# A change to a kernel

A Trainium2 kernel in raw Bass. Each change is traced through the code before it is run; then its result is given, and at the end why.

## The inputs

From the reference program:

~~~python
D_MODEL = 1024
BATCH = 1
SEQ = 512
DEPTH = 2
A_HEADS = 4
A_HEAD_DIM = 64
A_WIDTH = A_HEADS * 2 * A_HEAD_DIM
Q_BLOCK = 128
B_WIDTH = 512
B_GROUPS = 4
B_GROUP_DIM = B_WIDTH // B_GROUPS
B_CHUNK = 128
C_HEADS = 8
C_HEAD_DIM = 64
C_WIDTH = C_HEADS * C_HEAD_DIM
C_PATTERNS = ((128, 1), (512, 4), (2048, 16))
C_BLOCK = 128
N_BRANCH = 3
BRANCH_WIDTH = 512
IN_COLS = 4 * A_WIDTH + 3 * B_WIDTH + 4 * C_WIDTH + N_BRANCH * D_MODEL
ROPE_THETA = 500000.0
ROPE_FRAC = 4
EPS = 1e-6
HEAD_DIM = 64
GROUP_HEADS = 4
GROUP_WIDTH = GROUP_HEADS * HEAD_DIM
N_GROUPS = 4
MIX_WIDTH = N_GROUPS * GROUP_WIDTH
BLOCK = 128
NEG_INF = -1e30
FOX_H = GROUP_HEADS
FOX_BIAS_INIT = 3.0
MLA_H = GROUP_HEADS
MLA_Q_RANK = D_MODEL // 4
MLA_KV_RANK = D_MODEL // 8
MLA_NOPE = HEAD_DIM
MLA_ROPE = HEAD_DIM // 2
MLA_V = HEAD_DIM
ROPE_THETA_2 = 10000.0
SB_H = GROUP_HEADS
SWA_H = GROUP_HEADS
SWA_KV_H = 2
WINDOW = 128
D_FF = ((8 * D_MODEL + 767) // 768) * 256
ALPHA = (2.0 * DEPTH) ** 0.25
def setup_inputs(seed=0):
    out = dict(first_inputs(seed))
    for name, value in second_inputs(seed + 1).items():
        if name != "x":
            out[name + "_2"] = value
    return out
def setup_inputs(seed=0):
    import zlib
    import numpy as np
    out = dict(_drawn_inputs(seed))
    spreads = {}
    factors = {'lam_k1': 2.705,
     'lam_q2': 2.928,
     'subln_g': 3.949,
     'sgu_ln_g': 7.19,
     'sgu_ln_b': 8.0,
     'fox_b_f_2': 64.0,
     'mla_g_q_2': 8.0,
     'mla_g_kv_2': 7.242,
     'swa_sinks_2': 7.216,
     'mix_g_2': 5.257}
    for name, (base, spread) in spreads.items():
        noise = np.random.default_rng([zlib.crc32(name.encode()), seed]).standard_normal(out[name].shape)
        drawn = base * np.exp(spread * noise) if base else spread * noise
        out[name] = __import__('jax').numpy.asarray(drawn.astype(out[name].dtype))
    for name, factor in factors.items():
        out[name] = (out[name] * factor).astype(out[name].dtype)
    return out
~~~

## The kernel

This version passes the check below. Parts that the changes do not touch are left out, as marked.

~~~python
import math
from contextlib import ExitStack
import concourse.bass as bass
from concourse import mybir
F32 = mybir.dt.float32
F32R = mybir.dt.float32r
I32 = mybir.dt.int32
ALU = mybir.AluOpType
ACT = mybir.ActivationFunctionType
AX = mybir.AxisListType
DEPTH = 2
SEQ = 512
D = 1024
P = 128
NB = SEQ // P
# ... lines 16 to 20 left out
LN_EPS = 1e-5
ALPHA = (2.0 * DEPTH) ** 0.25
NEG = -(2.0 ** 100)
HD = 64
# ... lines 25 to 31 left out
N_ATT = 8
N_A = 4
# ... lines 34 to 41 left out
MIX_TILES = ((len(B2_TILES) + 1) // 2, len(B2_TILES) // 2)
FF_PARTS = (12, 10)
FF_FIRST = (0, FF_PARTS[0])
# ... lines 45 to 56 left out
C_SEL = 7 * P
# ... lines 58 to 76 left out
    def wait(self, value=None):
        self.eng.wait_ge(self.sem, self.n if value is None else value)
# ... lines 79 to 98 left out
def program(nc, x_in, pos_in, const_in, mask_in, swa_in, rope2_in, col_in, w_in, row1_in,
            row2_in, out):
    ctx = ExitStack()
    with ctx:
# ... lines 103 to 105 left out
        def sb(name, shape, dt=F32, at=None):
# ... lines 107 to 128 left out
        mult = sb("mult", [P, SEQ])
# ... lines 130 to 141 left out
        pn = [sb(f"pn{i}", [P, SEQ]) for i in range(2)]
        pT = [sb(f"pT{i}", [P, SEQ]) for i in range(2)]
        sz = [sb(f"sz{i}", [P, SEQ]) for i in range(2)]
        z_t = sb("z_t", [P, SEQ])
# ... lines 146 to 154 left out
        small = sb("small", [P, 64])
# ... lines 156 to 173 left out
        cq_t = [sb(f"cq_t{i}", [P, SEQ], at=addr[name]) for i, name in enumerate(("mult", "vs0"))]
        qr_t = sb("qr_t", [P, SEQ], at=addr["act_hi"] + 11 * 4 * SEQ)
# ... lines 176 to 191 left out
        ps = [ctx.enter_context(nc.psum_tensor(f"bank{i}", [P, SEQ], F32)) for i in range(8)]
        PT, S, T, R, O = ps[0:2], ps[2:4], ps[4:6], ps[6], ps[7]
        TOK = ps[2:6]
        sel_r = sb("sel_r", [P, 4 * P], F32R, at=addr["const"] + 4 * C_SEL)
        cum_r = sb("cum_r", [P, SEQ], F32R, at=addr["ext2"])
# ... lines 197 to 211 left out
        ident = const[:, C_IDENT:C_IDENT + P]
# ... lines 213 to 263 left out
        scores_ready = sem("scores_ready")
# ... lines 265 to 267 left out
        t_ready = sem("t_ready")
        t_out = sem("t_out")
# ... lines 270 to 363 left out
        FIRST_ADD = (0, 1, 2, 6)
# ... lines 365 to 395 left out
        def entry_hi(act, e, tb, halves=(0, 1)):
            for half in halves:
                act.wait_ge(xt_ready, place(e, tb, half))
                nc.scalar.activation(block_of(h_hi, half, tb), by_k(entry_banks(e, tb)[half]), ACT.Copy).then_inc(xt_hi, 1)
# ... lines 400 to 405 left out
        def rms(st, e, tb):
            st.wait(st(nc.scalar.activation(junk[:, :], x[:, tb, :], ACT.Square, accum_out=small[:, 56 + tb:57 + tb])))
            st.wait(st(nc.scalar.activation(small[:, 60 + tb:61 + tb], small[:, 56 + tb:57 + tb], ACT.Ln, scale=1.0 / D, bias=EPS)))
            nc.scalar.activation(small[:, tb:tb + 1], small[:, 60 + tb:61 + tb], ACT.Exp, scale=-0.5).then_inc(rms_ready, 1)
# ... lines 410 to 414 left out
        def ln_stat(act, st, i, tb):
            act.wait_ge(ln_centre, NB * i + tb + 1)
            st.wait(st(nc.scalar.activation(junk[:, :], x[:, tb, :], ACT.Square, bias=small[:, 52 + tb:53 + tb],
                                            accum_out=small[:, 16 + tb:17 + tb])))
            st.wait(st(nc.scalar.activation(small[:, 20 + tb:21 + tb], small[:, 16 + tb:17 + tb], ACT.Ln,
                                            scale=1.0 / D, bias=LN_EPS)))
# ... lines 421 to 441 left out
        def tile_part(pe, n, b, before, ks, kt=KD, mov=None, at=0, done=unit_done):
# ... lines 443 to 452 left out
            if kt - 1 in ks:
                last.then_inc(done, 1)
# ... lines 455 to 474 left out
        def tok_block(n, j, tb, kts, st_hi, st_lo, banks=TOK):
# ... lines 476 to 482 left out
        def tok_unit(pe, n0, j, units, kts, st_hi, st_lo, before, banks=TOK):
# ... lines 484 to 495 left out
        def tok_group_by_block(pe, n0, units, kts, st_hi, st_lo, before, operand, after, banks=TOK):
# ... lines 497 to 501 left out
        def tok_rest_by_block(pe, n0, units, kts, st_hi, st_lo, after, banks=TOK):
# ... lines 503 to 561 left out
        def masked_max(bank, mask, to, low):
            return nc.vector.tensor_tensor_reduce(out=to, in0=bank, in1=mask, scale=-1.0, scalar=3.0e38,
                                                  op0=ALU.add, op1=ALU.min, accum_out=low)
# ... lines 565 to 568 left out
        SWA, MLA, SB, FOX = range(4)
        KIND = (SWA, SWA, MLA, MLA, SB, SB, FOX, FOX)
# ... lines 571 to 577 left out
        STEPS = NB * N_ATT
        PARTS, ENDS = {}, {}
        queue = [(name, k) for name in B2_TILES[3:] for k in range(B2_KT.get(name, KD))]
        for step in range(STEPS):
# ... lines 582 to 596 left out
        LATE = {0: "wv", 2: "cq", 4: "ckv", 7: "uv0", 10: "uv1", 11: "e1", 14: "sv0", 18: "sv1", 19: "e3",
# ... lines 598 to 602 left out
        STACK = 3 * 32
        qr_two, kr_two = [act_hi[:, 4 + j, :] for j in range(4)], act_lo[:, 4, :]
# ... lines 605 to 611 left out
        assert sum(signal is small_done for signal, _ in DONE.values()) == TOTAL2["small_done"]
        vw_t = ext[3][:, :].rearrange("p (b c) -> p b c", c=P)
        DEST = {"wq0": wq_t[0], "wq1": wq_t[1], "wk": wk_t, "ckv": ckv_t, "cq0": cq_t[0], "cq1": cq_t[1],
# ... lines 615 to 625 left out
        def v_of(a):
            return vw_t if KIND[a] == SWA else vs[a % 2]
        def head_of(a, m):
            i = a % 2
            return i + 2 * m if KIND[a] == SWA else 2 * i + m
        def first_key(a, qb):
            return max(0, qb - 1) * P if KIND[a] == SWA else 0
        def u_of(a, qb, m):
            return 8 * SOFTMAX[a] + 2 * qb + m
        def w_of(a, j):
            return 8 * (a - SB0) + 2 * j
        def banks(a, qb):
            if KIND[a] == SB:
                return (S, T)[qb % 2]
            return PT if a == N_ATT - 1 and qb % 2 == 0 else S
        def probs_at(a, qb):
            return sz if KIND[a] == FOX and qb % 2 else prob
        def sb_weights_at(j):
            return pT if j % 2 else (z_t, qr_t)
        def softplus_at(j):
            return pn if j % 2 else (rope_a, ext[3])
        def sums_of(a, j):
            return 6 * (a - SB0) + 2 * j
        WO_BANKS = ((*PT, S[0], R), (*T, O, S[1]))
        LAST_BANKS = tuple((S[c], T[c], S[c], T[c]) for c in range(2))
        TAIL = STEPS - NB - 1
# ... lines 652 to 657 stand in the diff
            return step >= 0 and KIND[step // NB] == SB
        mla_scale = (HD + HD // 2) ** -0.5
        def sync_program(sp):
            def load(n):
# ... lines 662 to 664 left out
                if n in KR_UNITS:
                    raw = raw_w[r % RAW][:, :].rearrange("p (k c) -> p k c", c=P)
                    gates = stored_at(n) - KR_AT + GATES_AT
                    for unit, cols in ((stored_at(n), slice(32, P)), (gates, slice(0, 32))):
# ... lines 669 to 710 left out
            def place1(at, n):
                for f in range(N_ATT):
                    for which, tile in enumerate("qk"):
                        if head_unit(tile, f) == n:
                            sp.wait_ge(qk_ready, at(qk_ready, 2 * f + which + 1))
                            for m in range(2):
                                own, other = slice(HD * m, HD * m + HD), slice(HD * (1 - m), HD * (2 - m))
                                dst = (k_two if which else q_two)[f % 2][m]
                                src = dst if which else q_lo
                                sp.dma_start(dst[other, :].bitcast(F32), src[own, :].bitcast(F32)).then_inc(qk_placed, 16)
                                if which:
                                    lo = k_lo[f % 2][m]
                                    sp.dma_start(lo[other, :].bitcast(F32), lo[own, :].bitcast(F32)).then_inc(qk_placed, 16)
            def exchange2(at, n):
                for which, (name, tile) in enumerate((("kr", "kr"), ("qr", "uqr"))):
                    if WHERE[tile][0] == n:
# ... lines 727 to 729 left out
                        if which:
                            sp.wait_ge(qk_ready, at(qk_ready, 1))
                            sp.dma_start(z_t[0:32, :], z_t[32:64, :]).then_inc(key_placed, 16)
            def place2(at, n):
                for i in range(2):
                    if WHERE["uqr"][0] + 1 + i == n:
                        sp.wait_ge(rope_split, at(rope_split, 1 + i))
                        if i:
                            sp.dma_start(kr_two[0:32, :].bitcast(F32), kr_two[32:64, :].bitcast(F32)).then_inc(stack_placed[0], 16)
# ... lines 739 to 794 left out
        def cast_extra(act, e):
            for i in range(2):
# ... lines 797 to 799 left out
                nc.scalar.activation(hi_of(u), raw_of(u), ACT.Copy).then_inc(extra_cast, 1)
# ... lines 801 to 807 left out
        def cast_to(act, n):
            for u in range(cast_units[0], min(n, UNITS - 1) + 1):
# ... lines 810 to 813 left out
                elif u in TURN:
                    act.wait_ge(raw_loaded[TURN[u] % RAW], 16 * loaded_parts(u))
                    nc.scalar.activation(hi_of(u), raw_of(u), ACT.Copy).then_inc(hi_cast, 1)
# ... lines 817 to 827 left out
        def gain_sums(pe, layer):
            pe.wait_ge(gain_diag_ready, layer + 1)
            diag = gain_diag[layer][:, :, :].rearrange("p k c -> p (k c)")
            for c in range(2):
                nc.tensor.matmul(T[c][:, :], ones_r[:, :].bitcast(F32) if layer else ones, diag[:, SEQ * c:SEQ * (c + 1)], start=True, stop=True).then_inc(gain_summed, 1)
        def gain_copies(act, layer):
            for c in range(2):
                act.wait_ge(gain_summed, 2 * layer + c + 1)
                nc.scalar.activation(gain_row[:, SEQ * c:SEQ * (c + 1)], T[c][:, :], ACT.Copy).then_inc(gain_ready, 1)
# ... lines 837 to 844 left out
        def tensor_block1(pe, layer):
# ... lines 846 to 923 left out
            def scores(a, qb):
                u, nk = 8 * a + 2 * qb, (qb + 1) * P
                i, bank, block_q = a % 2, banks1(a, qb), slice(qb * P, (qb + 1) * P)
# ... lines 927 to 935 left out
                for m in range(2):
                    nc.tensor.matmul(bank[m][:, 0:nk], q_two[i][m][:, block_q], k_lo[i][m][:, 0:nk], start=False, stop=True) \
                      .then_inc(scores_ready, 1)
            def transposes(a, qb):
                pe.wait_ge(probs_normed, at(probs_normed, 4 * a + qb + 1))
                for m in range(1 if a < N_A else 2):
                    i = ti1(a, qb, m)
                    if i >= 2:
                        pe.wait_ge(t_out, at(t_out, i - 1))
                    for b in range(qb + 1):
                        last = nc.tensor.transpose(T[i % 2][:, b * P:(b + 1) * P], pn[m][:, b * P:(b + 1) * P], ident)
                    last.then_inc(t_ready, 1)
            def pv(a, qb):
# ... lines 949 to 953 left out
                for m, b in head_block_order(1 if a < N_A else 2, range(qb + 1), a == LAST):
                    if b == 0:
                        pe.wait_ge(t_out, at(t_out, ti1(a, qb, m) + 1))
                    rows = slice(0, P) if a < N_A else slice(HD * m, HD * m + HD)
# ... lines 958 to 961 left out
            def fill(a, qb, half):
                if fill_of(a, qb):
                    tile1(head_unit(*fill_of(a, qb)), half)
# ... lines 965 to 1044 left out
        def scalar_block1(act, st, layer):
# ... lines 1046 to 1123 left out
            def raw_copy(tile, f):
# ... lines 1125 to 1132 left out
                nc.scalar.activation(raw_t[tile == "k"][:, :], PT[n % 2][:, :], ACT.Copy,
                                     scale=HD ** -0.5 if tile == "q" else 1.0).then_inc(tile_out[n % 2], 1)
# ... lines 1135 to 1158 left out
            def softmax_exp(a, qb, m):
                u, nk = 8 * a + 2 * qb + m, (qb + 1) * P
                act.wait_ge(max_ready, at(max_ready, u + 1))
                nc.scalar.activation(prob[m][:, 0:nk], prob[m][:, 0:nk], ACT.Exp, scale=-1.0,
                                     bias=small[:, 24 + 2 * qb + m:25 + 2 * qb + m],
                                     accum_out=small[:, 32 + 2 * qb + m:33 + 2 * qb + m]).then_inc(probs_ready, 1)
            def pT_copy(a, qb):
                for m in range(1 if a < N_A else 2):
                    i = ti1(a, qb, m)
                    act.wait_ge(t_ready, at(t_ready, i + 1))
                    w = 4 * a + qb - (1 if a < N_A else 0)
                    if a == N_A and qb == 0:
                        w = 4 * a
                    if w > 0:
                        act.wait_ge(pv_done, at(pv_done, w))
                    nc.scalar.activation(pT[i % 2][:, 0:(qb + 1) * P], T[i % 2][:, 0:(qb + 1) * P], ACT.Copy) \
                      .then_inc(t_out, 1)
# ... lines 1176 to 1228 left out
        def first_entry(dve, e, n, lam_dots):
            def gain_copy(c):
                dve.wait_ge(gain_summed, c + 1)
                nc.vector.tensor_copy(gain_row[:, SEQ * c:SEQ * (c + 1)], T[c][:, :]).then_inc(gain_ready, 1)
# ... lines 1233 to 1259 left out
        def vector_block1(dve, st, layer):
# ... lines 1261 to 1345 left out
            for g in range(4):
# ... lines 1347 to 1355 left out
                bias = rowp[:, 2 * SEQ + g * P:2 * SEQ + (g + 1) * P].unsqueeze(1).to_broadcast([P, NB, P])
                nc.vector.tensor_tensor(rope_a[:, :].rearrange("p (c t) -> p c t", c=NB),
                                        R[:, :].rearrange("p (c t) -> p c t", c=NB), bias, ALU.add).then_inc(r_out, 1)
# ... lines 1359 to 1368 left out
            def rotate(tile, f):
# ... lines 1370 to 1382 left out
                if which:
                    for m in range(2):
                        own = slice(HD * m, HD * m + HD)
# ... lines 1386 to 1393 left out
            def row_max(a, qb, m):
                u, nk = 8 * a + 2 * qb + m, (qb + 1) * P
                dve.wait_ge(scores_ready, at(scores_ready, u + 1))
# ... lines 1397 to 1405 left out
            def normalise(a, qb):
                nk = (qb + 1) * P
# ... lines 1408 to 1410 left out
                if a or qb:
                    dve.wait_ge(t_ready, at(t_ready, ti1(a, qb - 1, 1) + 1 if qb else ti1(a - 1, 3, 1) + 1))
                if a < N_A:
                    st.wait(st(nc.vector.tensor_scalar(small[:, 41:42], small[:, 41:42], small[:, 8:9], None, ALU.mult)))
                    st.wait(st(nc.vector.tensor_scalar(prob[1][:, 0:nk], prob[1][:, 0:nk], small[:, 41:42], None, ALU.mult)))
# ... lines 1416 to 1418 left out
                else:
                    st.wait(st(nc.vector.tensor_scalar(pn[0][:, 0:nk], prob[0][:, 0:nk], small[:, 40:41], None, ALU.mult)))
# ... lines 1421 to 1471 left out
            for mm in range(KD):
                if mm == 0 and layer + 1 < DEPTH:
                    gain_diagonal(dve, layer + 1)
                for i in range(3):
                    done = before1(B1_GATE) + 3 * mm + i + 1
                    dve.wait_ge(tile_out[0], at(tile_out[0], done))
# ... lines 1478 to 1480 left out
                    dve.wait_ge(tile_out[1], at(tile_out[1], done))
# ... lines 1482 to 1495 left out
        def tensor_block2(pe, layer):
            at, n0, e, ff = Counts(names, DEPTH + layer), first_unit(DEPTH + layer), ENTRY2[layer], ENTRY_FF[layer]
            def part(name, ks):
# ... lines 1499 to 1503 left out
                done = at(tile_out[t % 2], t // 2)
# ... lines 1505 to 1511 left out
            def v_transpose(name):
                tile_wait(name)
                r_free(name)
                for b in range(NB):
                    last = nc.tensor.transpose(R[:, b * P:(b + 1) * P], DEST[name][:, b * P:(b + 1) * P], ident)
                last.then_inc(r_ready, 1)
            def sum_squares(name, squares):
                pe.wait_ge(sq_ready, at(sq_ready, SQUARES[name]))
                r_free(name)
                bank = S[1] if name == "e7" else R
                if name[0] == "e":
                    nc.tensor.matmul(bank[:, :], ones_r[:, :], sq_hi[:, :], start=True, stop=False)
                    last = nc.tensor.matmul(bank[:, :], ones_r[:, :], sq_lo[:, :], start=False, stop=True)
                else:
                    last = nc.tensor.matmul(bank[:, :], ones_r[:, :].bitcast(F32), squares[:, :], start=True, stop=True)
                last.then_inc(r_ready, 1)
            def operands_wait(a):
                tile_wait(q_name(a))
                tile_wait(k_name(a))
                if KIND[a] == FOX:
                    pe.wait_ge(gate_ready, at(gate_ready, 1))
                elif KIND[a] == MLA:
# ... lines 1534 to 1539 stand in the diff
                        return
                    if w == 0:
                        pe.wait_ge(max_ready, at(max_ready, u_of(SB0 - 1, NB - 1, 1) + 1))
                    elif w == 2:
                        pe.wait_ge(t_out, at(t_out, u_of(SB0 - 1, NB - 1, 1) + 1))
# ... lines 1545 to 1550 left out
                elif a == N_ATT - 1:
                    pe.wait_ge(max_ready, at(max_ready, u_of(*step_before(a, qb, 2), m) + 1))
                elif a or qb:
                    pe.wait_ge(max_ready, at(max_ready, u_of(*step_before(a, qb), m) + 1))
            def scores(a, qb):
                kind, k0, k1 = KIND[a], first_key(a, qb), (qb + 1) * P
                nk, block_q = k1 - k0, slice(qb * P, (qb + 1) * P)
# ... lines 1558 to 1592 stand in the diff
                if a:
                    pe.wait_ge(o_out, at(o_out, a))
# ... lines 1595 to 1607 stand in the diff
                if j == 0:
                    operands_wait(a)
                bank_wait(a, j, 0)
                q, k, S = DEST[q_name(a)], DEST[k_name(a)], banks(a, j)
                for m in range(2):
                    rows = slice(HD * m, HD * m + HD)
                    nc.tensor.matmul(S[m][:, lo:SEQ], k[rows, lo:lo + P], q[rows, lo:SEQ], start=True, stop=True) \
                      .then_inc(sb_scores, 1)
            def sb_between(a, j):
                lo, w, S = (NB - 1 - j) * P, w_of(a, j), banks(a, j)
                for m in range(2):
                    if j == 0:
                        pe.wait_ge(sb_soft, at(sb_soft, w + m + 1))
                        nc.tensor.matmul(S[m][:, lo:SEQ], neg_tri_r.bitcast(F32), softplus_at(j)[m][:, lo:SEQ], start=False, stop=True,
# ... lines 1622 to 1625 left out
                    for part in (sp_high[i], sp_low[i]):
                        nc.tensor.matmul(S[m][:, lo:SEQ], neg_tri_r, part[:, lo:SEQ], start=False, stop=True, skip_group_check=True)
                    pe.wait_ge(sb_sum, at(sb_sum, sums_of(a, j - 1) + m + 1))
                    for part in (sum_high[m], sum_low[m]):
                        last = nc.tensor.matmul(S[m][:, lo + P:SEQ], neg_ones_r, part[:, lo + P:SEQ],
                                                start=False, stop=True, skip_group_check=True)
                    last.then_inc(sb_cum, 1)
            def sb_pv(a, j):
# ... lines 1634 to 1637 left out
                for m in range(2):
                    rows = slice(HD * m, HD * m + HD)
# ... lines 1640 to 1642 left out
            def step_scores(step):
                (sb_scores_of if is_sb(step) else scores)(*divmod(step, NB))
            def between(step):
                if is_sb(step):
                    sb_between(*divmod(step, NB))
                else:
                    probs_transpose(*divmod(step, NB), 0)
                    probs_transpose(*divmod(step, NB), 1)
            def weighted_v(step):
                (sb_pv if is_sb(step) else pv)(*divmod(step, NB))
            def fill(step, half):
                for name in dict.fromkeys(name for name, k in PARTS[step, half]):
                    part(name, [k for other, k in PARTS[step, half] if other == name])
            def late_work(name):
                if name == "cq":
                    sum_squares(name, sz[0])
                elif name == "ckv":
                    sum_squares(name, z_t)
                elif name[0] == "e":
                    sum_squares(name, nrm)
                else:
                    v_transpose(name)
            def out_block(j, tb):
                return tok_block(n0 + B2_WO + j, j, tb, KD, act_hi, act_lo, WO_BANKS[0])
# ... lines 1667 to 1684 stand in the diff
                    j = OUT_FILL[step]
                    split_wait(pe, n0 + B2_WO + j)
                    pe.wait_ge(y_ready, at(y_ready, 4))
                    pe.wait_ge(r_out, at(r_out, R2["fv1"] + 1))
                    out_block(j, NB - 1)
                if step and not beside:
                    between(step - 1)
# ... lines 1692 to 1697 stand in the diff
            out_block(0, 0)
            weighted_v(STEPS - 2)
            out_block(0, 1)
            between(STEPS - 1)
# ... lines 1702 to 1705 left out
            weighted_v(STEPS - 1)
# ... lines 1707 to 1733 left out
            def gate_up(first, tiles, units):
                for j in range(first, first + tiles):
                    done = [tiles_before + j for tiles_before in MIX_TILES]
# ... lines 1737 to 1785 left out
        def scalar_block2(act, st, layer):
# ... lines 1787 to 1809 left out
            def tile_copy(name):
# ... lines 1811 to 1816 left out
                scale = 1.0
                if name[1] == "q" and name[0] != "c":
                    scale = mla_scale if name[0] == "u" else HD ** -0.5
                nc.scalar.activation(DEST[name][:, :], PT[t % 2][:, :], ACT.Copy, scale=scale) \
                  .then_inc(tile_out[t % 2], 1)
            def v_copy(name):
# ... lines 1823 to 1827 left out
                nc.scalar.activation(dst, R[:, :].rearrange("p (b c) -> p b c", c=P), ACT.Copy).then_inc(r_out, 1)
            def rstd(name, dst, width):
                act.wait_ge(r_ready, at(r_ready, R2[name] + 1))
                nc.scalar.activation(dst[:, :], (S[1] if name == "e7" else R)[:, :], ACT.Ln, scale=1.0 / width, bias=EPS).then_inc(r_out, 1)
                act.wait_ge(r_out, at(r_out, R2[name] + 1))
                nc.scalar.activation(dst[:, :], dst[:, :], ACT.Exp, scale=-0.5).then_inc(rs_ready, 1)
            def output_copy(a):
                act.wait_ge(pv_done, at(pv_done, 4 * a + 4))
                if a in (2, 3, 4, 5):
                    act.wait_ge(y_ready, at(y_ready, a - 1))
                nc.scalar.activation(OUT_AT[a][:, :], O[:, :], ACT.Copy).then_inc(o_out, 1)
                if a % 2:
                    act.wait_ge(o_out, at(o_out, a + 1))
                    if a == N_ATT - 1:
                        act.wait_ge(y_ready, at(y_ready, 6))
                    st(nc.scalar.activation(nrm[:, :], OUT_AT[a - 1][:, :], ACT.Square))
# ... lines 1844 to 1863 stand in the diff
                    el = prob[m][:, lo:SEQ]
                    act.wait_ge(sb_masked, at(sb_masked, w + m + 1))
                    if w == 0:
                        act.wait_ge(probs_normed, at(probs_normed, NB * SB0))
                    else:
                        act.wait_ge(sb_soft, at(sb_soft, w + m - 1))
                    st.wait(st(nc.scalar.activation(el, banks(a, j)[m][:, lo:SEQ], ACT.Abs)))
                    st.wait(st(nc.scalar.activation(el, el, ACT.Exp, scale=-1.0)))
                    nc.scalar.activation(el, el, ACT.Ln, bias=1.0).then_inc(sb_ln, 1)
            def sb_weights(a, j):
                lo, w = (NB - 1 - j) * P, w_of(a, j)
                for m in range(2):
                    act.wait_ge(sb_cum, at(sb_cum, w + m + 1))
                    act.wait_ge(pv_done, at(pv_done, NB * a + j - 1))
                    nc.scalar.activation(sb_weights_at(j)[m][:, lo:SEQ], banks(a, j)[m][:, lo:SEQ], ACT.Exp) \
# ... lines 1879 to 1888 left out
            def gate_log():
# ... lines 1890 to 1892 left out
                st.wait(st(nc.scalar.activation(el, el, ACT.Exp, scale=-1.0)))
                nc.scalar.activation(el, el, ACT.Ln, bias=1.0).then_inc(gate_ln, 1)
# ... lines 1895 to 1903 left out
            for step in range(STEPS):
# ... lines 1905 to 1912 left out
                elif late == "ckv":
                    rstd("ckv", z_t, P)
# ... lines 1915 to 1918 left out
                if LATE.get(step) == "ckv":
                    latent_squares(("ckv",), (z_t,))
# ... lines 1921 to 1928 left out
                    softmax_exp(a, qb, 1)
                if LATE.get(step) == "cq":
                    latent_squares(("cq0", "cq1"), sz)
                if step != FILL_FIRST:
# ... lines 1933 to 1944 stand in the diff
            pT_copy(N_ATT - 1, NB - 1)
            cast_to(act, n0 + B2_WO + 3)
            output_copy(N_ATT - 1)
            cast_to(act, n0 + B2_WO + 4)
# ... lines 1949 to 1958 left out
            def silu(units, first, j):
                done = [tiles_before + first for tiles_before in MIX_TILES]
                act.wait_ge(unit_done, units + 2 * j + 1)
                act.wait_ge(tile_out[1], at(tile_out[1], done[1] + j))
                nc.scalar.activation(nrm[:, :], PT[0][:, :], ACT.Silu).then_inc(tile_out[0], 1)
            def cast_seven(h, ks):
                for k in ks:
                    q, p = divmod(k, PAIRS)
# ... lines 1967 to 1974 left out
                    nc.scalar.activation(hi_slot(turn), seven_source(q, p, down_raw, sum_raw), ACT.Copy).then_inc(seven_cast, 1)
            def cast_last(i):
                n = n0 + B2_LAST + i
                act.wait_ge(last_loaded[i], 16 * (layer + 1))
                nc.scalar.activation(hi_of(n), raw_of(n), ACT.Copy).then_inc(last_cast, 1)
# ... lines 1980 to 1995 left out
        def ln_entry(dve, st, e, i, n, residual):
            split_to(dve, n)
            dve.wait_ge(ln_rows_loaded, 16 * (i + 1))
            for tb in range(NB):
                residual(tb)
                gained = ln_gain(st, i, tb)
                if tb == NB - 1:
                    st.wait(gained)
                    for c in range(2):
                        ln_scale(dve, i, tb, slice(SEQ * c, SEQ * (c + 1))).then_inc(norm_in, 1)
# ... lines 2006 to 2016 left out
        def residual_sum(dve, before, n_end, c, scale, tb, sums, banks=TOK):
# ... lines 2018 to 2020 left out
            nc.vector.scalar_tensor_tensor(out=x[:, tb, cols], in0=x[:, tb, cols], scalar=scale,
                                           in1=banks[tb][:, :], op0=ALU.mult, op1=ALU.add, **acc).then_inc(tok_out, 1)
        def centre(dve, done, tb):
            dve.wait_ge(tok_out, done)
# ... lines 2025 to 2035 left out
        def vector_block2(dve, st, layer):
# ... lines 2037 to 2048 left out
            if layer == 0:
                dve.wait_ge(sel_loaded, 16)
                st(nc.vector.tensor_copy(sel_r[:, :], const[:, C_SEL:C_SEL + 4 * P]))
# ... lines 2052 to 2054 left out
            st(nc.vector.memset(rope_b[0:32, :], 0.0))
            for h in range(4):
                st(nc.vector.tensor_scalar(small[:, 48 + h:49 + h], colp[:, P2_SINK + h:P2_SINK + h + 1], -1.0, None, ALU.mult))
            st.wait()
            def row_max(a, qb, m):
                u, c = u_of(a, qb, m), 2 * qb + m
                nm = small[:, 24 + c:25 + c]
                nk = (qb + 1) * P - first_key(a, qb)
                dve.wait_ge(scores_ready, at(scores_ready, u + 1))
                if u >= 2:
                    dve.wait_ge(probs_normed, at(probs_normed, u // 2 - (KIND[a] == FOX and not is_sb(NB * a + qb - 1))))
                if (a, qb) == (SB0 + 2, 0):
                    dve.wait_ge(sb_low, at(sb_low, TOTAL2["sb_low"]))
# ... lines 2068 to 2074 stand in the diff
                st.wait(st(top_))
# ... lines 2076 to 2082 stand in the diff
                    dve.wait_ge(probs_normed, at(probs_normed, u // 2))
# ... lines 2084 to 2095 stand in the diff
                rot = rot2[name]
                st(nc.vector.tensor_tensor(rope_a[:, :], raw_t[buf][:, :], cos[:, :], ALU.mult))
                st.wait(st(nc.vector.tensor_tensor(rot[:, :], rot[:, :], sin[:, :], ALU.mult)))
                nc.vector.tensor_tensor(dst[:, :], rope_a[:, :], rot[:, :], ALU.add).then_inc(qk_ready, 1)
            def split_key():
                high, low = slice(32, 64), slice(64, 96)
                st(nc.vector.tensor_copy(kr_two[high, :], z_t[high, :]))
                st.wait(st(nc.vector.tensor_copy(kr_two[low, :], z_t[low, :])))
                nc.vector.tensor_tensor(kr_two[low, :], z_t[low, :], kr_two[low, :].bitcast(F32), ALU.subtract).then_inc(rope_split, 1)
            def split_query():
                st.wait(st(nc.vector.tensor_copy(qr_hi[:, :], qr_t[:, :])))
                nc.vector.tensor_tensor(qr_lo[:, :], qr_t[:, :], qr_hi[:, :].bitcast(F32), ALU.subtract).then_inc(rope_split, 1)
# ... lines 2108 to 2125 left out
            def gate_sums():
# ... lines 2127 to 2132 left out
                st.wait(st(nc.vector.tensor_scalar(cum_r[:, :], cos[:, :], 0.0, None, ALU.mult)))
                st.wait(st(nc.vector.tensor_copy(cum_r[0:4, :], cum)))
                nc.vector.tensor_tensor(cum_r[32:36, :], cum, cum_r[0:4, :].bitcast(F32), ALU.subtract) \
                  .then_inc(gate_ready, 1)
            def sb_mask(a, j):
                own, w = slice((NB - 1 - j) * P, (NB - j) * P), w_of(a, j)
                for m in range(2):
                    dve.wait_ge(sb_scores, at(sb_scores, w + m + 1))
                    bank = banks(a, j)[m][:, own]
                    nc.vector.tensor_tensor(bank, bank, sbmask[:, :], ALU.add).then_inc(sb_masked, 1)
            def sb_softplus_sum(a, j):
# ... lines 2144 to 2146 left out
                elif w == 2:
                    dve.wait_ge(t_ready, at(t_ready, u_of(SB0 - 1, NB - 1, 1) + 1))
# ... lines 2149 to 2284 left out
            def product(units, first, j, out):
                done = [tiles_before + first for tiles_before in MIX_TILES]
                dve.wait_ge(tile_out[0], at(tile_out[0], done[0] + j + 1))
                dve.wait_ge(unit_done, units + 2 * j + 2)
                nc.vector.tensor_tensor(out, nrm[:, :], PT[1][:, :], ALU.mult).then_inc(tile_out[1], 1)
                dve.wait_ge(tile_out[1], at(tile_out[1], done[1] + j + 1))
# ... lines 2291 to 2334 left out
            def add_product(h, q):
                bank, (rows, half, sign) = SEVEN[q][1], ADDED_TO[q]
                scale = ALPHA if h == 0 and q in FIRST_ADD else 1.0
# ... lines 2338 to 2369 left out
        with nc.Block() as block:
# ... lines 2371 to 2393 left out
            def _(dve):
# ... lines 2395 to 2410 left out
                for c in range(2):
                    ln_scale(dve, i, NB - 1, slice(c * SEQ, (c + 1) * SEQ)).then_inc(final_ready, 1)
# ... lines 2413 to 2443 left out
def _block2_units(np, w_in, w_uq, w_ukv, w_o, w_gate, w_up, w_down):
# ... lines 2445 to 2461 left out
        units.append(np.concatenate(parts, axis=1))
# ... lines 2463 to 2465 left out
    for hf in range(2):
        for j in range(FF_FIRST[hf], FF_FIRST[hf] + FF_PARTS[hf]):
            units += [_t_unit(np, w_gate[:, P * j:P * j + P]), _t_unit(np, w_up[:, P * j:P * j + P])]
        rows = w_down[FF_FIRST[hf] * P:(FF_FIRST[hf] + FF_PARTS[hf]) * P]
# ... lines 2470 to 2483 left out
    for at, width, half in ((C_ROPE1, HD, HD // 8), (C_ROPE2, 32, 16)):
# ... lines 2485 to 2512 left out
def kernel(**inputs):
# ... lines 2514 to 2522 left out
    rows = lambda v: np.broadcast_to(v.reshape(1, -1), (P, v.size))
# ... lines 2524 to 2542 left out
        row2.append(np.stack([np.concatenate([rows(v) for v in pair], axis=1) for pair in pairs]))
# ... lines 2544 to 2557 left out
~~~

## The check

Each version is built for the chip and then run in the instruction-level simulator with its race detector on. The run must end, and the outputs must be finite and agree with the reference within bounds. A version can fail by a data race, a semaphore race, a deadlock, NaN or inf, wrong values, a read of memory that it has not written, or a refusal by the build. The simulator fills memory that was never written with NaN and refuses most reads of bytes that still belong to an earlier tile. The race detector takes semaphore waits and drains, with what follows from them, as order. Queue order serves between TensorE's matmuls and transposes, except in the row-tile case below; on another engine it does not order a compute instruction's write after an earlier compute instruction's read, whatever the distance. It also counts as data races, when nothing orders them, two engines on one PSUM bank and 32-partition quadrant, reads included; two matmuls from different row tiles of one tiling mode into one bank and quadrant; and two Pool instructions in which different Q7 cores both read or both write the same 16 partitions, the cores being counted from each operand's start partition. A wait on an engine's compute instruction covers its earlier compute instructions. Most reads of SBUF or PSUM bytes last written under another tensor's name are refused, padding included.

## Change 1, to the kernel above

~~~diff
--- before.py
+++ after.py
@@ -652,6 +652,20 @@
         assert not any(PARTS[step, half] for step in range(TAIL, STEPS) for half in range(2))
         OUT_FILL = {TAIL + 2: 0, TAIL + 3: 1}
         OUT_AT = (ext[0], ext[1], ext[0], ext[1], ext[0], ext[1], ext[3], rope_a)
+        TOGETHER = ((0, 0), (0, 2), (1, 0), (1, 2), (2, 0), (3, 0), (6, 0))
+        GROUPS = []
+        for step in range(STEPS):
+            a, qb = divmod(step, NB)
+            if (a, qb - 1) in TOGETHER:
+                GROUPS[-1] += (step,)
+            else:
+                GROUPS.append((step,))
+        GROUP_AT = {group[0]: i for i, group in enumerate(GROUPS)}
+        def second(a, qb):
+            return (a, qb - 1) in TOGETHER
+        def columns(a, qb):
+            at = qb * P - first_key(a, qb - 1) if second(a, qb) else 0
+            return slice(at, at + (qb + 1) * P - first_key(a, qb))
         def step_before(a, qb, steps=1):
             return divmod(NB * a + qb - steps, NB) if NB * a + qb >= steps else None
         def is_sb(step):
@@ -1534,6 +1548,8 @@
                     pe.wait_ge(qk_ready, at(qk_ready, 2))
                     pe.wait_ge(key_placed, at(key_placed, 16))
             def bank_wait(a, qb, m):
+                if second(a, qb):
+                    return
                 if KIND[a] == SB:
                     w = w_of(a, qb)
                     if m:
@@ -1558,35 +1574,35 @@
                 if qb == 0:
                     operands_wait(a)
                 q, k = DEST[q_name(a)], DEST[k_name(a)]
-                S = banks(a, qb)
+                S = [bank[:, columns(a, qb)] for bank in banks(a, qb)]
                 for m in range(2):
                     bank_wait(a, qb, m)
                     rows = slice(HD * m, HD * m + HD)
-                    last = nc.tensor.matmul(S[m][:, 0:nk], q[rows, block_q], k[rows, k0:k1], start=True, stop=(kind == SWA))
+                    last = nc.tensor.matmul(S[m], q[rows, block_q], k[rows, k0:k1], start=True, stop=(kind == SWA))
                     if kind == SWA:
                         last.then_inc(scores_ready, 1)
                 for m in range(2):
                     h = head_of(a, m)
                     if kind == FOX:
-                        nc.tensor.matmul(S[m][:, 0:nk], sel_r[:, h * P:(h + 1) * P], cum_r[:, 0:nk],
+                        nc.tensor.matmul(S[m], sel_r[:, h * P:(h + 1) * P], cum_r[:, 0:nk],
                                          start=False, stop=True).then_inc(scores_ready, 1)
                     elif stacked(a, qb):
                         if m == 0 and (qb == 0 or a % 2 == 0):
                             pe.wait_ge(stack_placed[a % 2], at(stack_placed[a % 2], (112, 96)[a % 2]))
-                        nc.tensor.matmul(S[m][:, 0:nk], qr_two[2 * m + a % 2][0:STACK, block_q], kr_two[0:STACK, 0:nk],
+                        nc.tensor.matmul(S[m], qr_two[2 * m + a % 2][0:STACK, block_q], kr_two[0:STACK, 0:nk],
                                          start=False, stop=True).then_inc(scores_ready, 1)
                     elif kind == MLA:
                         r0 = HD * m + 32 * (a % 2)
                         r = slice(r0, r0 + 32)
-                        nc.tensor.matmul(S[m][:, 0:nk], qr_t[r, block_q], z_t[r, 0:nk], start=False, stop=True,
+                        nc.tensor.matmul(S[m], qr_t[r, block_q], z_t[r, 0:nk], start=False, stop=True,
                                          tile_position=(r0, 0)).then_inc(scores_ready, 1)
             def probs_transpose(a, qb, m):
-                u, nk = u_of(a, qb, m), (qb + 1) * P - first_key(a, qb)
+                u, own = u_of(a, qb, m), columns(a, qb)
                 pe.wait_ge(probs_normed, at(probs_normed, u // 2 + 1))
-                if u >= 2:
+                if u >= 2 and not second(a, qb):
                     pe.wait_ge(t_out, at(t_out, u - 1))
-                for b in range(nk // P):
-                    last = nc.tensor.transpose(T[m][:, b * P:(b + 1) * P], pn[m][:, b * P:(b + 1) * P], ident)
+                for b in range(own.start, own.stop, P):
+                    last = nc.tensor.transpose(T[m][:, b:b + P], pn[m][:, b:b + P], ident)
                 last.then_inc(t_ready, 1)
             def v_wait(a):
                 pe.wait_ge(r_out, at(r_out, R2[v_name(a)] + 1))
@@ -1595,13 +1611,13 @@
             def pv(a, qb):
                 if qb == 0:
                     v_wait(a)
-                b0 = first_key(a, qb) // P
+                b0, c0 = first_key(a, qb) // P, columns(a, qb).start
                 for m, b in head_block_order(2, range(b0, qb + 1), KIND[a] == FOX):
                     if b == b0:
                         pe.wait_ge(t_out, at(t_out, u_of(a, qb, m) + 1))
                     rows = slice(HD * m, HD * m + HD)
                     last = nc.tensor.matmul(O[rows, qb * P:(qb + 1) * P], v_of(a)[:, b, rows],
-                                            pT[m][:, (b - b0) * P:(b - b0 + 1) * P], start=(b == b0), stop=(b == qb))
+                                            pT[m][:, c0 + (b - b0) * P:c0 + (b - b0 + 1) * P], start=(b == b0), stop=(b == qb))
                 last.then_inc(pv_done, 1)
             def sb_scores_of(a, j):
                 lo = (NB - 1 - j) * P
@@ -1667,18 +1683,22 @@
             first_tiles(pe, e, n0, (at(tile_out[0], 0), at(tile_out[1], 0)))
             part(FIRST[2], range(KD))
             AHEAD_FROM = STEPS - NB
-            for step in range(STEPS):
+            for i, group in enumerate(GROUPS):
+                step = group[0]
                 if step == FILL_FIRST:
                     fill(step, 0)
                 if step < AHEAD_FROM:
-                    step_scores(step)
+                    for own in group:
+                        step_scores(own)
                 elif step + 1 < STEPS:
                     step_scores(step + 1)
-                if step >= 2:
-                    weighted_v(step - 2)
+                if i >= 2:
+                    for own in GROUPS[i - 2]:
+                        weighted_v(own)
                 beside = step and not is_sb(step - 1) and step not in OUT_FILL
                 if beside:
-                    between(step - 1)
+                    for own in GROUPS[i - 1]:
+                        between(own)
                 if step != FILL_FIRST:
                     fill(step, 0)
                 if step in OUT_FILL:
@@ -1692,6 +1712,11 @@
                 fill(step, 1)
                 if step in LATE:
                     late_work(LATE[step])
+                for own in group[1:]:
+                    fill(own, 0)
+                    fill(own, 1)
+                    if own in LATE:
+                        late_work(LATE[own])
                 if step == AHEAD_FROM - 1:
                     step_scores(step + 1)
             pe.wait_ge(max_ready, at(max_ready, u_of(N_ATT - 1, NB - 2, 1) + 1))
@@ -1844,20 +1869,21 @@
                     st.wait()
                     nc.scalar.activation(sq_tmp[:, :], OUT_AT[a][:, :], ACT.Square).then_inc(sq_parts, 1)
             def softmax_exp(a, qb, m):
-                u, nk, c = u_of(a, qb, m), (qb + 1) * P - first_key(a, qb), 2 * qb + m
+                u, c = u_of(a, qb, m), 2 * qb + m
                 act.wait_ge(max_ready, at(max_ready, u + 1))
                 if KIND[a] == SWA:
                     sink = colp[:, P2_SINK + head_of(a, m):P2_SINK + head_of(a, m) + 1]
                     st(nc.scalar.activation(small[:, 44 + m:45 + m], sink, ACT.Exp, bias=small[:, 24 + c:25 + c]))
-                nc.scalar.activation(probs_at(a, qb)[m][:, 0:nk], probs_at(a, qb)[m][:, 0:nk], ACT.Exp, scale=-1.0, bias=small[:, 24 + c:25 + c],
+                own = probs_at(a, qb)[m][:, columns(a, qb)]
+                nc.scalar.activation(own, own, ACT.Exp, scale=-1.0, bias=small[:, 24 + c:25 + c],
                                      accum_out=small[:, 32 + c:33 + c]).then_inc(probs_ready, 1)
             def pT_copy(a, qb):
-                nk = (qb + 1) * P - first_key(a, qb)
+                own = columns(a, qb)
                 for m in range(2):
                     act.wait_ge(t_ready, at(t_ready, u_of(a, qb, m) + 1))
-                    if 4 * a + qb:
+                    if 4 * a + qb and not second(a, qb):
                         act.wait_ge(pv_done, at(pv_done, 4 * a + qb))
-                    nc.scalar.activation(pT[m][:, 0:nk], T[m][:, 0:nk], ACT.Copy).then_inc(t_out, 1)
+                    nc.scalar.activation(pT[m][:, own], T[m][:, own], ACT.Copy).then_inc(t_out, 1)
             def sb_softplus(a, j):
                 lo, w = (NB - 1 - j) * P, w_of(a, j)
                 for m in range(2):
@@ -1933,12 +1959,15 @@
                     tiles_out([name for name in ENDS[step, 0] if name not in ("uk0", "uv0")])
                 if is_sb(step - 1):
                     sb_weights(*divmod(step - 1, NB))
-                elif step:
-                    pT_copy(*divmod(step - 1, NB))
+                elif step and not second(a, qb):
+                    for own in GROUPS[GROUP_AT[step] - 1]:
+                        pT_copy(*divmod(own, NB))
                 if "uv0" in ENDS[step, 0]:
                     tile_copy("uv0")
-                if step >= NB + 1 and qb == 1:
-                    output_copy(a - 1)
+                if GROUP_AT.get(step, 0) >= 2:
+                    done = GROUPS[GROUP_AT[step] - 2][-1]
+                    if done % NB == NB - 1:
+                        output_copy(done // NB)
                 if step == GATE_STEP:
                     gate_log()
                 casts_of((*ended, *ENDS[step, 0]))
@@ -2068,7 +2097,8 @@
                 elif (a, qb) == (SB0 + 2, 1):
                     dve.wait_ge(sb_cum, at(sb_cum, TOTAL2["sb_cum"]))
                 mask = swa[:, head_of(a, m), 2 * P - nk:2 * P] if KIND[a] == SWA else causal[:, SEQ - nk:SEQ]
-                top_ = masked_max(banks(a, qb)[m][:, 0:nk], mask, probs_at(a, qb)[m][:, 0:nk], nm)
+                own = columns(a, qb)
+                top_ = masked_max(banks(a, qb)[m][:, own], mask, probs_at(a, qb)[m][:, own], nm)
                 if KIND[a] != SWA:
                     top_.then_inc(max_ready, 1)
                     return
@@ -2076,7 +2106,7 @@
                 h = head_of(a, m)
                 nc.vector.tensor_tensor(nm, nm, small[:, 48 + h:49 + h], ALU.min).then_inc(max_ready, 1)
             def normalise(a, qb):
-                u, nk = u_of(a, qb, 0), (qb + 1) * P - first_key(a, qb)
+                u, own = u_of(a, qb, 0), columns(a, qb)
                 l, r = small[:, 32 + 2 * qb:34 + 2 * qb], small[:, 40:42]
                 dve.wait_ge(probs_ready, at(probs_ready, u + 2))
                 if NB * a + qb > TAIL:
@@ -2084,12 +2114,12 @@
                 if KIND[a] == SWA:
                     st.wait(st(nc.vector.tensor_tensor(l, l, small[:, 44:46], ALU.add)))
                 st.wait(st(nc.vector.reciprocal(r, l)))
-                if u:
+                if u and not second(a, qb):
                     dve.wait_ge(t_ready, at(t_ready, u))
                 if (a, qb) == (SB0 + 2, 0):
                     dve.wait_ge(sb_cum, at(sb_cum, TOTAL2["sb_cum"]))
-                st.wait(st(nc.vector.tensor_scalar(pn[0][:, 0:nk], probs_at(a, qb)[0][:, 0:nk], small[:, 40:41], None, ALU.mult)))
-                nc.vector.tensor_scalar(pn[1][:, 0:nk], probs_at(a, qb)[1][:, 0:nk], small[:, 41:42], None, ALU.mult) \
+                st.wait(st(nc.vector.tensor_scalar(pn[0][:, own], probs_at(a, qb)[0][:, own], small[:, 40:41], None, ALU.mult)))
+                nc.vector.tensor_scalar(pn[1][:, own], probs_at(a, qb)[1][:, own], small[:, 41:42], None, ALU.mult) \
                   .then_inc(probs_normed, 1)
             def rotate(name, buf, dst):
                 dve.wait_ge(rot_loaded[buf], at(rot_loaded[buf], 128 if name == "qr" else 96))
~~~

### Trace

1. Hunks in order.
- Tables: `TOGETHER` joins steps into `GROUPS`; `second` marks the later member; `columns` gives it its own column range.
- `bank_wait`: returns at once for a second member, dropping its `max_ready` wait.
- `scores`: matmuls write `bank[:, columns(a, qb)]` of `banks(a, qb)`.
- `probs_transpose`: `pn` to `T[m]` at own columns; `t_out` wait dropped for a second member.
- `pv`: reads `pT[m]` from `c0`.
- TensorE loop: runs over groups; scores, `weighted_v`, `between`, fills and late work per member.
- `softmax_exp`, `pT_copy`: own columns of `prob`, `T`, `pT`; `pv_done` wait dropped for a second member.
- ScalarE loop: `pT_copy` for the previous group; `output_copy` two groups later.
- `row_max`, `normalise`: own columns of the bank, `prob`, `pn`; `t_ready` wait dropped for a second member.

2. The groups. Step = 4a + qb. The pairs are (0,1), (2,3), (4,5), (6,7), (8,9), (12,13), (24,25). All other steps stand alone: 10, 11, 14 to 23, 26 to 31. `KIND` makes heads 0 and 1 SWA, 2 and 3 MLA, 6 FOX.

3. Do the column ranges fit a 512-column bank?
- (0,0): `first_key` 0, columns 0:128. (0,1): at = 128 − 0, width 256 − 0, columns 128:384.
- (0,2): `first_key` 128, width 384 − 128 = 256, columns 0:256. (0,3): at = 384 − `first_key(0,2)` = 256, width 512 − 256, columns 256:512.
- MLA and FOX pairs: 0:128 and 128:384.
The largest end is 512, so every output stays inside one bank, and the widths equal `nk` of `k[rows, k0:k1]` and of the masks.

4. Which banks does a pair use? `banks` returns `PT if a == N_ATT - 1 and qb % 2 == 0 else S`. No pair has a = 7 and none is SB, so both members write `S[0]` and `S[1]`, that is `ps[2]` and `ps[3]`, over 128 partitions, all four quadrants.

5. First trip on TensorE, group (0,1), from `for own in group: step_scores(own)`:
- M1: `S[0][:, 0:128]`, rows 0:64, `.then_inc(scores_ready, 1)`, count 1.
- M2: `S[1][:, 0:128]`, rows 64:128, count 2.
- M3: `S[0][:, 128:384]`, count 3.
- M4: `S[1][:, 128:384]`, count 4.
Between M2 and M3 stand only `bank_wait(0, 1, 0)`, which now ends at `if second(a, qb): return`. `operands_wait` runs for `qb == 0` only. Each bank keeps one row tile for SWA, so M1 and M3 are ordered by the queue, and the Trainium skill's page "TensorE: Matmul & The Clock Gate" states that matmuls start and end in program order.

6. The reader. `row_max(0, 0, 0)` has u = 0 and waits `dve.wait_ge(scores_ready, at(scores_ready, u + 1))`, count 1, which covers M1 alone. `if u >= 2` is false, and (0,0) is neither `(SB0 + 2, 0)` nor `(SB0 + 2, 1)`. Then `masked_max(banks(a, qb)[m][:, own], ...)` reads `S[0][:, 0:128]` on VectorE.

7. Is this read ordered with M3, which writes the same bank?
- Read before M3: the line that gave this was `pe.wait_ge(max_ready, at(max_ready, u_of(*step_before(a, qb), m) + 1))`. For (0,1,0) it asked for count 1, raised after the masked max. The early return skips it.
- M3 before the read: VectorE would need `scores_ready` at 3, or a wait on a later TensorE instruction. The printed wait is 1. A wait ahead of the read on a TensorE signal that already came after M3 in the old order would have been a cycle there, where M3 itself waited for this read through `max_ready`. The callers of `row_max` are left out, but the diff does not touch them, so no such wait has been added.
The two accesses are therefore unordered in both directions.

8. Do disjoint columns save it? The bytes differ, 0:128 against 128:384. The check counts two engines on one PSUM bank and quadrant as a race, reads included. The Trainium skill's page "PSUM — Partial Sum Buffer" states that a different address in the same bank and quadrant still collides, and that guards go by bank and quadrant and not by address. M3 on TensorE and the masked max on VectorE share `ps[2]` on all four quadrants. This is a bank conflict. The same holds for M4 against `row_max(0, 0, 1)`, which waits for count 2 and reads `ps[3]`.

9. Middle and last pairs. Group (2,3): (0,2,0) has u = 4 and TensorE waits `max_ready` at `u_of(0,1,0) + 1` = 3, which orders its write after both earlier reads of `S[0]`. The matmul of (0,3,0) then has no wait, while `row_max(0,2,0)` waits for count 5 only, and that matmul raises count 7. The extra wait on `probs_normed` at 2 comes from VectorE itself. The conflict recurs. In group (24,25) the `start=True` matmul of step 25 follows the accumulating matmul of step 24 with no wait and meets `row_max(6,0,m)` in the same way.

10. Written-bits. For MLA and FOX the second member's `start=True` clears the bits of the whole bank. The first member's `start=False, stop=True` matmuls were issued earlier in the same `scores` call, so its sum is complete, and only bits are cleared. Values survive.

11. The `T` banks. `between` for group (0,1): transposes of step 0 write `T[0][:, 0:128]` and raise `t_ready` to 1. Step 1, u = 2, waits `probs_normed` at 2, skips `t_out` through `not second(a, qb)`, and writes `T[0][:, 128:384]`. `pT_copy(0, 0)` waits `t_ready` at 1 and reads `T[0][:, 0:128]` on ScalarE. Nothing printed ties that copy to the step 1 transposes, so `ps[4]` and `ps[5]` carry a second bank conflict, later in the run than step 8.

12. SBUF ranges. `pn` and `pT` of a second member use columns that the first does not. For (0,3), `pT[m][:, 256:512]` overlaps 128:384 read by `pv(0,1)`; the copy for (0,2) just before waits `pv_done` at 2, which covers it. In `normalise(0,3)`, `pn` is covered by the `t_ready` wait at u = 4 in `normalise(0,2)`. These close.

13. A cycle? ScalarE issues `pT_copy` of group (0,1) in step 2, which needs `between` on TensorE trip 1, after the scores of steps 2 and 3 and `probs_normed` 2. Those scores need `max_ready` 3 and 4, which need steps 0 and 1 only. At step 3, `second` skips the copy. At step 16, `is_sb(15)` is false and `GROUP_AT[16]` exists. `output_copy(0)` falls at step 6, needing `pv_done` 4 from trip 3, whose scores of (1,2) need only step 5. The fill and tile waits are left out, so a cycle through them cannot be traced.

14. Weighing. Shapes, bank limits and written-bits hold, and the printed waits show no cycle in the first trips. The conflict of steps 5 to 8 has no ordering on any schedule and arises at the first attention group of block 2, layer 0, before any possible later cycle. The `T` conflict follows it. The forecast is a data race: TensorE writing `S[0][:, 128:384]` against the VectorE read of `S[0][:, 0:128]`.

Verdict before the run: it fails with a data race (chance of passing: 6 in 100).

### Result

The version failed with a data race.

~~~text
PsumBankConflict: PSUM bank conflict (core 0): DVE READ(bank2) and the earlier PE WRITE(bank2) both use PSUM bank 2, partitions 0-31, and nothing orders them: the earlier instruction is PE instruction #5299 and engine DVE is only synchronized with PE instructions through #5297.
Prior Instruction I-7620 :  PE Matmult out=[dt.float32@bank2_set+128:[[512, 128], [1, 256]]] in=[dt.float32@wk_t_131_set:[[512, 64], [1, 256]], dt.float32@wq_t0_129_set+128:[[512, 64], [1, 128]]] start_tensor_calc=True stop_tensor_calc=True tile_size=(64, 128) tile_position=(0, 0)  update:S[scores_ready]++1
Current Instruction I-20482 : DVE TENSOR_TENSOR_REDUCE_ADD_MIN wait:S[scores_ready]>=129 out=[dt.float32@prob0_85_set:[[512, 128], [1, 128]], dt.float32@small_103_set+24:[[64, 128], [1, 1]]] in=[dt.float32@bank2_set:[[512, 128], [1, 128]], dt.float32@swa_68_set+128:[[1024, 128], [1, 128]], 300000000000000000000000000000000000000, -1] isa_opcode=174 verify=True op_name=TENSOR_TENSOR_REDUCE_ADD_MIN rd1_en=True subdim=0 shape=CustomDveShape.TTSS imm2=0.0 row=1 perf_max=0 stateful=False 
~~~

## Trying a fix

Steps 5 to 8 found it: DVE's masked max of bank2 columns 0:128 waits `scores_ready`>=129, covering PE #5297, while #5299 writes bank2+128. A repair needs that wait to count the second member's score too; step 11's `T` copy needs likewise for `t_ready`.

~~~diff
--- before.py
+++ after.py
@@ -1881,5 +1881,5 @@
                 own = columns(a, qb)
                 for m in range(2):
-                    act.wait_ge(t_ready, at(t_ready, u_of(a, qb, m) + 1))
+                    act.wait_ge(t_ready, at(t_ready, u_of(a, qb, m) + (3 if (a, qb) in TOGETHER else 1)))
                     if 4 * a + qb and not second(a, qb):
                         act.wait_ge(pv_done, at(pv_done, 4 * a + qb))
@@ -2090,5 +2090,5 @@
                 nm = small[:, 24 + c:25 + c]
                 nk = (qb + 1) * P - first_key(a, qb)
-                dve.wait_ge(scores_ready, at(scores_ready, u + 1))
+                dve.wait_ge(scores_ready, at(scores_ready, u + (3 if (a, qb) in TOGETHER else 1)))
                 if u >= 2:
                     dve.wait_ge(probs_normed, at(probs_normed, u // 2 - (KIND[a] == FOX and not is_sb(NB * a + qb - 1))))
~~~

Each first member's reader now waits for the second member's write to the same bank, two counts later, and the next group's write still waits for both readers. TensorE issues both members' scores without a `max_ready` wait between them, and `probs_normed` of the second member needs no `T` copy, so the raised counts close no printed cycle. The risk left is a deadlock through left-out loops, above all the later `output_copy` and the moved fills. Chance of passing: 62 in 100.

The patched version passed the check.

The run confirms that the waits for both members' writes clear the conflict and that the moved fills and `output_copy` build no deadlock, the risk that the try left open over left-out lines; the patched version was not run on a chip. It cures the fault by real order. Given up is the overlap of the first member's reads with the second's writes. The `t_ready` hunk was not tested alone. The try says that a repair needs the raised count; that is one way, since keeping the `max_ready` wait of `bank_wait` for a second member would order the same two accesses.

## Why change 1 failed

Two engines on one PSUM bank and quadrant with no order between them can collide even at disjoint columns, and change 1 dropped the waits that gave the order. The rule comes from the check and from the Trainium skill's page "PSUM — Partial Sum Buffer". On a chip an overlap raises the collision error and readers mostly get wrong data (not run). Before the change `bank_wait` protected the score banks through `max_ready`, and the `t_out` wait of `probs_transpose` protected `T`.

The trace in hindsight. Step 10 has one slip: it puts the first member's `start=False` matmuls in the same `scores` call as the second member's `start=True`, but `for own in group: step_scores(own)` gives each member its own call. The first call ends before the second begins, so the conclusion that the values survive stands. Steps 5 to 8 hold and decided it. Step 7 rested on the left-out callers of `row_max`; the message settles that doubt, since VectorE is synchronized only through #5297. Step 13 left a cycle through the fill and tile waits untraced; the patched version ran to its end, so its waits close none. The second conflict, which step 11 draws from the printed waits for `ps[4]` and `ps[5]`, was not shown by a run; the patched version orders those accesses through the later `t_ready` wait.

To carry over. When two steps are packed into disjoint columns of one PSUM bank and a wait is dropped, check that every access of that bank by one engine, read or write, is ordered with every access by another engine to the same bank and quadrant, not only with those to its own columns.
